# A change to a kernel

A Trainium2 kernel in raw Bass. Each change is traced through the code before it is run; then its result is given, and at the end why.

## The inputs

From the reference program:

~~~python
D_MODEL = 1024
BATCH = 1
SEQ = 256
DEPTH = 1
NORM_EPS = 1e-6
D_FF = 2816
ATTN_HEAD_DIM = 64
ATTN_HEADS_PER_GROUP = 4
ATTN_GROUPS = ((128, 1), (512, 4), (2048, 16))
N_ATTN_GROUPS = 3
ATTN_WIDTH = N_ATTN_GROUPS * ATTN_HEADS_PER_GROUP * ATTN_HEAD_DIM
ATTN_OUT_WIDTH = ATTN_HEADS_PER_GROUP * ATTN_HEAD_DIM
ROPE_THETA = 500000.0
ROPE_DIM = ATTN_HEAD_DIM // 4
RWKV_HEAD_DIM = 64
RWKV_WIDTH = D_MODEL
RWKV_HEADS = RWKV_WIDTH // RWKV_HEAD_DIM
DECAY_LORA = 64
ICLR_LORA = 64
GATE_LORA = 160
RWKV_GN_EPS = 64e-5
RWKV_STREAM = 3 * RWKV_WIDTH + DECAY_LORA + ICLR_LORA + GATE_LORA
IN_COLS = 3 * ATTN_WIDTH + RWKV_STREAM + 2 * D_MODEL
DEPTH_2 = 2
CHUNK = 64
Q_BLOCK = 128
HEAD_DIM = 64
D_MIX = D_MODEL
A_HEADS = 6
A_LEFT_CHUNKS = 8
A_REL_MAX = 128
A_NUM_REL = CHUNK + A_REL_MAX
B_HEADS = 5
IDX_HEADS = 8
IDX_DIM = 32
TOPK_MAX = 256
C_HEADS = 5
C_Q_RANK = 384
C_KV_RANK = 256
C_NOPE = 64
C_ROPE = 32
C_V = 64
ROPE_THETA_2 = 10000.0
EPS = 1e-6
NEG = -1e30
def setup_inputs(seed=0):
    out = dict(first_inputs(seed))
    for name, value in second_inputs(seed + 1).items():
        if name != "x":
            out[name + "_2"] = value
    return out
def setup_inputs(seed=0):
    import zlib
    import numpy as np
    out = dict(_drawn_inputs(seed))
    spreads = {}
    factors = {'rwkv_w2': 8.0,
     'rwkv_ln_b': 3.312,
     'ffn1_norm_2': 2.746,
     'a_rel_bias_2': 3.902,
     'c_q_norm_2': 8.0,
     'c_kv_norm_2': 8.0,
     'ffn2_norm_2': 4.004,
     'final_norm_2': 2.843}
    for name, (base, spread) in spreads.items():
        noise = np.random.default_rng([zlib.crc32(name.encode()), seed]).standard_normal(out[name].shape)
        drawn = base * np.exp(spread * noise) if base else spread * noise
        out[name] = jnp.asarray(drawn.astype(out[name].dtype))
    for name, factor in factors.items():
        out[name] = (out[name] * factor).astype(out[name].dtype)
    return out
~~~

## The kernel

This version passes the check below. Parts that the changes do not touch are left out, as marked.

~~~python
from contextlib import ExitStack
import itertools
import math
import numpy as np
import concourse.bass as bass
from concourse import mybir
F32 = mybir.dt.float32
F32R = mybir.dt.float32r
ALU = mybir.AluOpType
ACT = mybir.ActivationFunctionType
AX = mybir.AxisListType.X
D = 1024
# ... lines 13 to 121 left out
def const_table():
# ... lines 123 to 125 left out
    at = 0
    def put(name, a):
        nonlocal at
        a = np.asarray(a, np.float32).reshape(128, -1)
        cols[name] = (at, a.shape[1])
        parts.append(a)
        at += a.shape[1]
# ... lines 133 to 139 left out
    put("i64", t == s)
    def lower(k):
        return (s >> (k + 1) == t >> (k + 1)) & ((s >> k) % 2 == 1) & ((t >> k) % 2 == 0)
    def upper(k):
        return (s >> (k + 1) == t >> (k + 1)) & ((s >> k) % 2 == 0) & ((t >> k) % 2 == 1)
    put("m0t", upper(0))
# ... lines 146 to 152 stand in the diff
        inv = np.power(f(theta), -(np.arange(half, dtype=f) * f(2.0 / d))).astype(f)
        ang = (np.arange(256, dtype=f)[:, None] * inv[None, :]).astype(f)
        sh = lambda a: a.reshape(2, 128, half).transpose(1, 0, 2)
        return sh(np.cos(ang)), sh(np.sin(ang))
# ... lines 157 to 161 left out
    for tt in range(2):
# ... lines 163 to 172 left out
    at, out = 0, {}
# ... lines 174 to 177 left out
class Marks:
    def __init__(self, nc, ctx):
        self.nc, self.ctx = nc, ctx
        self.sem, self.by, self.n, self.at, self.freer = {}, {}, {}, {}, {}
        self.real = False
        self.had = {}
    def add(self, name, by=1):
# ... lines 185 to 190 left out
    def sig(self, name, *keys):
        self.n[name] += self.by[name]
        for k in keys:
            self.at[name][k] = self.n[name]
            if k[0] == "free":
                self.freer[k[1]] = name
        return self.sem[name], self.by[name]
    def mark(self, name, key):
        self.at[name][key] = self.n[name]
    def last(self, name):
        return name, self.n[name]
    def freed(self, tile):
        return tile is not None and (self.freer.get(tile, "dve"), ("free", tile))
    def due(self, eng, *tokens):
        out = {}
        for t in tokens:
            if not t:
                continue
            name, key = t
            if isinstance(key, int):
                v = key
            elif self.real:
                v = self.at[name][key]
            else:
                v = self.at[name].get(key, 0)
            if self.had.get((eng, name), 0) < v:
                self.had[eng, name] = v
                out[name] = (self.sem[name], v)
        return list(out.values())
class Dry:
    def then_inc(self, *a):
        return self
    def wait_ge(self, *a):
        return self
    def matmul(self, *a, **k):
        return self
    def transpose(self, *a, **k):
        return self
    def activation(self, *a, **k):
        return self
    def tensor_tensor(self, *a, **k):
        return self
# ... lines 233 to 248 left out
    def max(self, *a, **k):
        return self
# ... lines 251 to 254 left out
class Slots:
    def __init__(self, idx):
        self.free = [(i, None) for i in idx]
        self.at = {}
    def take(self, key):
        assert self.free, key
        self.at[key] = self.free.pop(0)
    def give(self, key):
        self.free.append((self.at[key][0], key))
def staggered(gens, depth):
    gens = iter(gens)
    live = []
    while True:
        if len(live) < depth:
            g = next(gens, None)
            if g is not None:
# ... lines 271 to 284 left out
    for _ in main:
        next(side, 0)
    for _ in side:
        pass
class Order:
# ... lines 290 to 298 left out
        self.bank = Slots(range(8))
# ... lines 300 to 315 left out
        for _ in range(3):
# ... lines 317 to 331 left out
        for _ in parts:
            pass
    def do(self, *step):
        if step[:5] in self.blanks and self.bank.free:
            self.steps.append(("fill", self.blanks.pop(step[:5])) + self.bank.free[0])
        self.steps.append(step)
        ready = self.ready
        for eng, us in PACE.get(step[0], ()):
            self.now[eng] = max(self.now[eng], ready) + us
            ready = self.now[eng] + HOP
        if step[0] != "split":
            self.ready = ready
    def woven(self, steady, rest, *chains):
# ... lines 345 to 348 left out
        while live:
            able = [c for c in live if not c[2]]
            if not able:
                idle += 1
                assert idle < 4, "every chain waits for another"
# ... lines 354 to 384 left out
        after = {2: self.lead_from, 3: self.lead_from, 4: self.last_from}.get(self.chunks[i][4], ())
# ... lines 386 to 402 left out
    def take(self, *key):
        i = self.number[key]
        while self.n_split <= i:
            self.feed_split()
        return i
    def feed(self):
        while self.n_split < len(self.chunks) and not any(
# ... lines 410 to 412 left out
        self.used.add(i)
        self.feed()
    def room(self, n):
        while len(self.bank.free) < n:
            yield 1
    def turn(self, tile, *step):
        self.bank.take(tile)
        self.do(*step)
        self.bank.give(tile)
    def turn_half(self, s, tt):
        for k in (0, 2, 4, 6):
            self.turn(("x", s, tt, k), "turn_x", s, tt, k)
    def tile(self, s, name, j, width, keys, nk, outs, lead=False):
        yield from self.room(2)
        for tt in range(2):
            self.bank.take((name, s, j, tt))
        n = len(keys)
        ids = {}
        order = [(h, kk, tt) for h in range(n) for kk in range(nk) for tt in range(2)]
        if lead:
            order.sort(key=lambda t: t[2])
        for x, (h, kk, tt) in enumerate(order):
            if h not in ids:
                ids[h] = self.take(*keys[h])
            use = [ids[h]] if (h, kk, tt) == max((t for t in order if t[0] == h), key=order.index) else []
            k = h * nk + kk
            self.do("proj", s, name, j, k, tt, ids[h], nk, width, k == 7, use)
            self.used.update(use)
            if k == 7:
                for step in outs:
                    self.do(step, s, name, j, width, tt)
                self.bank.give((name, s, j, tt))
            if lead and (k, tt) == (5, 0):
                self.turn_half(s, 1)
                self.feed()
            elif use and not lead:
                self.feed()
            if tt == 1 and not lead:
                if n > 1:
                    self.pump()
                if x < len(order) - 1:
                    yield 1
        if lead:
            self.mark("norm", s)
        yield 1
# ... lines 458 to 498 left out
        for tt in range(2):
# ... lines 500 to 531 left out
    def ffn(self, s, which):
        for _ in self.tile(s, "gh", 0, 512, [(which, "gh", 0), (which, "gh", 1)], 4, ["gh_silu"], lead=True):
# ... lines 534 to 540 left out
        for _ in self.tile(s, "gh", 1, 512, [(which, "gh", 2), (which, "gh", 3)], 4, ["gh_mul"]):
# ... lines 542 to 579 left out
    def mix1(self, s):
        for _ in self.tile(s, "qkv", 0, 512, [("mix1", "qkv", 0), ("mix1", "qkv", 1)], 4, ["proj_out"], lead=True):
# ... lines 582 to 584 left out
        for _ in self.shift(s, ("l", 0), ("mix1", "lora", 0), 2, 128):
            pass
        for _ in self.shift(s, ("l", 1), ("mix1", "lora", 1), 1, 128):
            pass
        self.do("lora_act", s)
        for j in range(1, 5):
            keys = [("mix1", "qkv", 2 * j), ("mix1", "qkv", 2 * j + 1)] if j < 4 else [("mix1", "qkv", 8)]
            for _ in self.tile(s, "qkv", j, 512 if j < 4 else 256, keys, 8 // len(keys), ["proj_out"]):
# ... lines 593 to 595 left out
        S, PT, st = self.slots["S1"], self.slots["P1"], self.slots["st1"]
# ... lines 597 to 643 left out
        for tt in range(2):
# ... lines 645 to 658 left out
        for tt in range(2):
# ... lines 660 to 677 left out
    def rwkv(self, s):
# ... lines 679 to 714 left out
        def group(g):
            G = g // 2
            def splits(n):
                for _ in range(n * (g > 5 and self.n_split <= self.number["mix1", "wo", 0])):
                    self.pump()
            def one(step, *a):
                self.bank.take((step, g) + a)
# ... lines 722 to 727 stand in the diff
            while ("k", G) not in ready:
                yield 1
            yield from self.room(2)
# ... lines 731 to 777 left out
            for hh in range(2):
                self.bank.give(("M", g, hh))
            self.mark("front", g)
            fronts.give(g)
# ... lines 782 to 818 stand in the diff
            for q in range(2):
                self.bank.take(("RP", g, q))
# ... lines 821 to 869 left out
        assert 2 not in (wholes.at[6][0], wholes.at[7][0])
    def mix2(self, s, l):
# ... lines 872 to 876 left out
        for _ in proj(0):
# ... lines 878 to 882 left out
        S, PT, st = self.slots["S", s], self.slots["P", s], self.slots["st", s]
# ... lines 884 to 1061 left out
        units = [unit(kind, h, tt, n) for kind, n in (("a", 6), ("c", 5), ("b", 5)) for tt in range(2) for h in range(n)]
        self.woven(products(), .5, outs(), index(), latent(), sparse(), near(), *units)
def build(nc, stages, x_in, wall, consts, rows, lorap, ebias, out):
# ... lines 1065 to 1067 left out
    P = Order(stages)
    offs = np.cumsum([0] + [128 * c[3] for c in P.chunks])
    with ExitStack() as ctx:
        M = Marks(nc, ctx)
# ... lines 1072 to 1075 left out
        def sb(name, shape, dt=F32):
            return ctx.enter_context(nc.sbuf_tensor(name, shape, dt))
        X = sb("X", [128, 2, 1024])
# ... lines 1079 to 1085 left out
        still = sb("still", [128, 256], F32R)
        small = sb("small", [128, 84])
        early = [None] * 6
# ... lines 1089 to 1095 stand in the diff
                if i == 3:
                    over.enter_context(nc.sbuf_tensor("between", [128, 3504], F32))
                early[i] = over.enter_context(nc.sbuf_tensor(f"early{i}", [128, 2048], F32R))
        arena = sb("arena", [128, NA])
        PS = ctx.enter_context(nc.psum_tensor("PS", [128, 8, 512], F32))
        def con(name):
            a, w = ctab[name]
            return C[:, a:a + w]
        def col(name, j):
            a, _ = clay[name]
# ... lines 1106 to 1109 left out
            def take(self, *shape):
                n = int(np.prod(shape))
                a = arena[:, self.at:self.at + n]
                self.at += n
                assert self.at <= NA, self.at
                if len(shape) == 1:
                    return a
                names = "abcde"[:len(shape)]
                return a.rearrange(f"p ({' '.join(names)}) -> p {' '.join(names)}",
                                   **{n_: s_ for n_, s_ in zip(names, shape)})
# ... lines 1120 to 1122 left out
        u2 = lambda t: t.rearrange("p (a k) -> p a k", a=2)
        u4 = lambda t: t.rearrange("p (u k) -> p u k", u=4)
        flat = lambda t: t.rearrange("p a b -> p (a b)")
        xn = GATE[:, 0, :].rearrange("p (t d) -> p t d", t=2)
        sp = Space(NA - 3072)
# ... lines 1128 to 1132 left out
        sp = Space()
# ... lines 1134 to 1143 left out
        sp = Space(rbase)
        KZV = [None, {q: sp.take(2, 256) for q in "kvr"}]
        class Front:
            def __init__(self):
                self.lw, self.Lc, self.ta, self.sq, self.kk, self.kt = [sp.take(256) for _ in range(6)]
                self.Pi, self.iP, self.Px = [sp.take(256) for _ in range(3)]
                self.kp, self.bt, self.wide, self.rk = self.lw, self.Lc, self.sq, self.sq
                self.st = sp.take(4)
        class Whole:
            def __init__(self):
# ... lines 1154 to 1160 stand in the diff
                                             (arena[:, sp.at:sp.at + 192], arena[:, sp.at + 192:sp.at + 320],
                                              arena[:, sp.at + 320:sp.at + 512])]
                self.Dm, self.DT = sp.take(4, 64), sp.take(4, 64)
                self.W1 = arena[:, sp.at:sp.at + 512].rearrange("p (u k) -> p u k", u=4)
# ... lines 1165 to 1168 left out
        FR, WH = [Front() for _ in range(2)], [Whole() for n in range(3)]
        sp.at = max(sp.at, end1)
        KZV[0] = {q: sp.take(2, 256) for q in "kvr"}
        LW, z = sp.take(1024), sp.take(2, 257)
        sp = Space()
        PJ = sp.take(2, 2376)
        VA = sp.take(2, 6, 65)
        sp = Space(5536)
# ... lines 1177 to 1195 left out
        VALUES = {"a": VA, "b": VB, "c": VC}
        HEADS = {"a": (0, 6, 16), "b": (384, 5, 22), "c": (704, 5, 27)}
# ... lines 1198 to 1203 stand in the diff
            return P.slots[kind].at[key][0]
        def before(kind, key):
            return P.slots[kind].at[key][1]
# ... lines 1207 to 1214 left out
        def sums(tt, nn, again=0):
# ... lines 1216 to 1319 left out
        def tensor_program(e):
# ... lines 1321 to 1366 left out
            def gu(s, m, i):
                hi, lo = whi[slot_of(i)], wlo[slot_of(i)]
                for g in range(2):
# ... lines 1370 to 1372 left out
                    for k in range(8):
# ... lines 1374 to 1378 left out
                        p = e.matmul(b[:, 0:256], lo[:, c0:c0 + 128], xh[:, k, :], start=False, stop=(k == 7),
                                     skip_group_check=True)
# ... lines 1381 to 1447 left out
                tile, nb = ("at", hh, tt, b0), min(4, 3 * (tt + 1) - b0)
# ... lines 1449 to 1496 left out
            def r_wide(s, g):
                for t in due(bank_free(("r_wide", g)), ("dve", ("wide", g))):
                    e.wait_ge(*t)
                turn(bank(("r_wide", g)), 0, FR[slot("front", g)].wide).then_inc(*M.sig("pe", ("wide", g)))
            def r_vb(s, g):
# ... lines 1502 to 1505 left out
                turn(b, 256, FR[slot("front", g)].bt).then_inc(*M.sig("pe", ("vb", g)))
            def r_ka(s, g):
# ... lines 1508 to 1511 left out
                turn(b, 256, WH[slot("whole", g)].AR[:, 0, :]).then_inc(*M.sig("pe", ("ka", g)))
# ... lines 1513 to 1530 left out
                p.then_inc(*M.sig("pe", ("pairs", g)))
            def units():
# ... lines 1533 to 1590 stand in the diff
                for t in due(bank_free(("RP", g, 0)), bank_free(("RP", g, 1)), ("act", ("w", g))):
                    e.wait_ge(*t)
                for c, tr, tp in ((2, 0, 1), (1, 0, 2), (3, 1, None)):
# ... lines 1594 to 1600 stand in the diff
                            c0 = tt * 128 + hh * 64
                            p = e.matmul(b[h, tp * 64:tp * 64 + 64], W_.W1[ps, u, 0:64], W_.B[ps, c0:c0 + 64],
                                         start=True, stop=True)
                p.then_inc(*M.sig("pe", ("rp", g)))
            def r_yp(s, g):
                W_ = WH[slot("whole", g)]
# ... lines 1607 to 1627 stand in the diff
                b = bank(("YP", g, q))
                for t in due(("dve", ("Ph", g)), ("dve", ("ST", g, c - 1))):
                    e.wait_ge(*t)
                for hh in range(2):
                    h = slice(64 * hh, 64 * hh + 64)
# ... lines 1633 to 1643 left out
            def r_var(s, g):
                for t in due(bank_free(("r_var", g)), ("act", ("sq2", g))):
                    e.wait_ge(*t)
                head_sums(bank(("r_var", g)), WH[slot("whole", g)].K).then_inc(*M.sig("pe", ("var", g)))
# ... lines 1648 to 1654 left out
            def r_turn2(s, g):
                for t in due(bank_free(("r_turn2", g)), ("dve", ("wide2", g))):
                    e.wait_ge(*t)
                turn(bank(("r_turn2", g)), 0, WH[slot("whole", g)].B).then_inc(*M.sig("pe", ("wide2", g)))
# ... lines 1659 to 1778 left out
        def scalar_program(e):
            due = lambda *t: M.due("act", *t)
            COLS = ("ident", ("c",))
            copy = ACT.Copy
# ... lines 1783 to 1870 left out
            def in2_out(s, name, j, w, tt):
# ... lines 1872 to 1877 left out
                elif j in (2, 3):
                    c0, h = ((768, slice(0, 2)), (1088, slice(2, 5)))[j - 2]
                    e.activation(PJ[:, tt, c0:c0 + 320], b[:, 0:320], copy).then_inc(*M.sig("act", ("bqk", s, j, tt)))
# ... lines 1881 to 1885 left out
            def shift_copy(s, sid, n, w):
                for t in due(("pe", ("shift", sid)), ("pool", ("z0",)), z_free(sid)):
                    e.wait_ge(*t)
                e.activation(z[0:w, 0:n, 1:257], bank(sid).rearrange("p (n t) -> p n t", n=2)[0:w, 0:n, :], copy).then_inc(
# ... lines 1890 to 1896 left out
            def att_qk(s, j):
# ... lines 1898 to 1901 left out
                e.activation(qT[:, j, :], b[:, 0:256], copy).then_inc(*M.sig("act", ("qk0", j)))
                e.activation(kT[:, j, :], b[:, 256:512], copy).then_inc(*M.sig("act", ("qk", j), ("free", tile)))
# ... lines 1904 to 1909 left out
            def att_turn(s, hh, tt, b0):
                tile, u, nb = ("at", hh, tt, b0), (hh, tt), min(4, 3 * (tt + 1) - b0)
# ... lines 1912 to 1914 left out
                e.activation(PTb[slot("P1", u)][:, b0 * 128:(b0 + nb) * 128], bank(tile)[:, 0:nb * 128], copy).then_inc(
# ... lines 1916 to 1918 left out
            def turn_merged(s, k, tt):
# ... lines 1920 to 1922 left out
                e.activation(yh[:, k:k + 2, tt * 128:(tt + 1) * 128],
                             bank(tile)[:, 0:256].rearrange("p (k t) -> p k t", k=2), copy).then_inc(
                    *M.sig("act", ("mgh", k, tt)))
            def r_tanh(s, g):
# ... lines 1927 to 1939 left out
                e.activation(F_.lw, F_.lw, copy, scale=0.5 * DECAY, bias=0.5 * DECAY).then_inc(
                    *M.sig("act", ("lw", g)))
            def r_exp(s, g):
# ... lines 1943 to 1947 left out
                e.activation(u4(F_.Px)[:, :, 1:64], u4(F_.Lc)[:, :, 0:63], ACT.Exp).then_inc(*M.sig("act", ("Px", g)))
            def r_vb(s, g):
# ... lines 1950 to 1952 left out
                e.activation(W_.st[:, 24:28].unsqueeze(2), u4(F_.Pi)[:, :, 63:64], copy).then_inc(
                    *M.sig("act", ("pc", g)))
                for t in due(("pe", ("vb", g))):
                    e.wait_ge(*t)
                e.activation(W_.VB, bank(("r_vb", g)), copy).then_inc(*M.sig("act", ("vb", g), ("free", ("r_vb", g))))
            def r_ka(s, g):
                W_, b = WH[slot("whole", g)], bank(("r_ka", g))
# ... lines 1960 to 1984 stand in the diff
                    e.wait_ge(*t)
                for q in range(2):
                    e.activation(y[:, :, q, :], u2(bank(("YP", g, q))[:, 0:128]), copy).then_inc(
                        *M.sig("act", ("ys", g), ("free", ("YP", g, q))))
            def r_sq(s, g):
# ... lines 1990 to 1992 left out
                e.activation(W_.K, W_.yc, ACT.Square).then_inc(*M.sig("act", ("sq2", g)))
            def r_fin(s, g):
                for t in due(("dve", ("fin", g))):
                    e.wait_ge(*t)
                e.activation(yh[:, g, :], WH[slot("whole", g)].y, copy).then_inc(*M.sig("act", ("yh", g)))
# ... lines 1998 to 2005 left out
            def lat_scale(s):
                for i, (c0, w, buf) in enumerate(latent):
                    for t in due(("pool", ("latr", s, i))):
                        e.wait_ge(*t)
                    e.activation(buf[:, 1, :], PJ[:, 1, c0:c0 + w], copy, scale=small[:, 2 * i + 1:2 * i + 2]).then_inc(
# ... lines 2011 to 2014 left out
            def latent_up(s, nm, tt, n, cw, i, end):
# ... lines 2016 to 2026 left out
                e.activation(o, b, copy).then_inc(*M.sig("act", tile, ("free", tile)))
            def turned(tile, o, *toks):
# ... lines 2029 to 2031 left out
                e.activation(o, u2(bank(tile))[0:w], copy).then_inc(*M.sig("act", tile, ("free", tile)))
            def turn_c(s, j):
                turned(("tc", s, j), CQK[0:96, j, :, :], ("pe", (("ixs", s, 0),)), ("pe", (("ixs", s, 1),)))
            def bias8(s):
                for t in due((f"bias{stages[s][1]}", ("eb",))):
                    e.wait_ge(*t)
                e.activation(EB, EB, copy, scale=8.0).then_inc(*M.sig("act", ("bias8", s)))
# ... lines 2039 to 2044 left out
            def turn_ik(s):
                for t in due(("pe", (("ik", s),))):
                    e.wait_ge(*t)
                e.activation(IKT, bank(("ik", s))[:, 0:256], copy).then_inc(*M.sig("act", ("ik", s), ("free", ("ik", s))))
# ... lines 2049 to 2054 left out
            def ix_sum(s, tt):
# ... lines 2056 to 2058 left out
                e.activation(SC[tt], bank(tile)[:, 0:128 * (tt + 1)], copy).then_inc(
# ... lines 2060 to 2088 left out
        def vector_program(e):
# ... lines 2090 to 2268 left out
            def merge(s, tt):
                for nn in range(2):
                    tile = ("wout", s, 2 * tt + nn)
                    o, g0 = [GATE[:, tt, c0 + nn * 512:c0 + nn * 512 + 512] for c0 in (1024, 0)]
# ... lines 2273 to 2293 left out
            def r_scan(s, g):
# ... lines 2295 to 2297 left out
                e.tensor_tensor_scan(F_.Lc, con("rst"), F_.lw, 0.0, ALU.mult, ALU.add).then_inc(
# ... lines 2299 to 2304 left out
            def r_key(s, g):
# ... lines 2306 to 2311 left out
                e.tensor_copy(u4(F_.wide), F_.st.unsqueeze(2).to_broadcast([128, 4, 64])).then_inc(
# ... lines 2313 to 2338 left out
            def r_scaled_r(g, F_, AR, r3):
                for t in due(("dve", ("mix", ("r", g // 2)))):
                    e.wait_ge(*t)
                e.tensor_tensor(AR[:, 1, :], r3, F_.Pi, ALU.mult).then_inc(*M.sig("dve", ("R", g)))
                e.scalar_tensor_tensor(F_.rk, r3, col("rk", g), F_.kp, ALU.mult, ALU.mult).then_inc(
                    *M.sig("dve", ("rk", g)))
            def r_bonus(s, g):
# ... lines 2346 to 2348 left out
                e.tensor_tensor(WH[slot("whole", g)].bv, v3, bank(("r_bonus", g))[:, 0:256], ALU.mult).then_inc(
                    *M.sig("dve", ("bv", g), ("free", ("r_bonus", g))))
            def r_masks(s, g):
# ... lines 2352 to 2355 left out
                for hh in range(2):
                    e.tensor_tensor(W_.T[:, hh, :, :, :].rearrange("p a t k -> p (a t) k"), u4(bank(("M", g, hh))), mar,
                                    ALU.mult).then_inc(*M.sig("dve", ("T", g), ("free", ("M", g, hh))))
            def r_dt(s, g):
# ... lines 2360 to 2396 stand in the diff
                b0, b1 = bank(("RP", g, 0)), bank(("RP", g, 1))
                for t in due(("pe", ("rp", g))):
                    e.wait_ge(*t)
                e.tensor_tensor(W_.Ph[:, 0, :], b1[:, 128:192], i64, ALU.add).then_inc(*M.sig("dve", ("Ph1", g)))
                e.tensor_tensor(W_.RB[:, 0:3:2, :], b1[:, 0:128].rearrange("p (c k) -> p c k", c=2), R[:, 1:4:2, :],
                                ALU.add).then_inc(*M.sig("dve", ("RB1", g), ("free", ("RP", g, 1))))
                e.tensor_tensor(W_.Ph[:, 1, :], b0[:, 64:128], i64, ALU.add).then_inc(*M.sig("dve", ("Ph2", g)))
                e.tensor_tensor(W_.RB[:, 1, :], b0[:, 0:64], R[:, 2, :], ALU.add).then_inc(
# ... lines 2405 to 2409 left out
                e.tensor_scalar(W_.ST[:, c, :], bank(("YP", g, q))[:, 128 + tt * 64:192 + tt * 64],
                                W_.st[:, 24 + c:25 + c], None, ALU.mult).then_inc(*M.sig("dve", ("ST", g, c)))
# ... lines 2412 to 2420 left out
                e.tensor_scalar(WH[slot("whole", g)].st[:, 4:8], bank(("r_var", g))[:, 0:4], 1.0 / 64, 64e-5, ALU.mult,
                                ALU.add).then_inc(*M.sig("dve", ("var", g), ("free", ("r_var", g))))
            def r_wide2(s, g):
# ... lines 2424 to 2426 left out
                e.tensor_copy(u4(W_.B), W_.st[:, 4:8].unsqueeze(2).to_broadcast([128, 4, 64])).then_inc(
# ... lines 2428 to 2549 left out
        def gpsimd_program(e):
# ... lines 2551 to 2574 left out
            def sumsq2(s, tt, nn):
                n, part = sums(tt, nn, 1), sums(tt, nn, 2)
# ... lines 2577 to 2618 left out
                e.tensor_scalar(F_.kp, F_.ta, 1.0, halved("ka", g), ALU.subtract, ALU.mult).then_inc(
                    *M.sig("pool", ("kp0", g)))
# ... lines 2621 to 2677 left out
        def _(e):
            sync_program(e)
        @block.tensor
        def _(e):
            tensor_program(e)
        @block.scalar
        def _(e):
            scalar_program(e)
        @block.vector
        def _(e):
            vector_program(e)
        @block.gpsimd
        def _(e):
# ... lines 2691 to 2694 left out
def kernel(**inputs):
    import concourse.bacc as bacc
    from concourse.bass_utils import run_bass_kernel_spmd
    I = {k: np.asarray(v) for k, v in inputs.items()}
# ... lines 2699 to 2705 left out
    def block(c):
        who, what, j, w, _ = c
# ... lines 2708 to 2746 left out
    at = 0
# ... lines 2748 to 2752 left out
    ctab, consts, _ = const_table()
    cols = consts[:, ctab["cols"][0]:sum(ctab["cols"])]
    def put(name, v, at=0):
        a, w = clay[name]
        n = v.size // 128
        cols[:, a + at:a + at + n] = v.reshape(n, 128).T
# ... lines 2759 to 2789 left out
~~~

## The check

Each version is built for the chip and then run in the instruction-level simulator with its race detector on. The run must end, and the outputs must be finite and agree with the reference within bounds. A version can fail by a data race, a semaphore race, a deadlock, NaN or inf, wrong values, a read of memory that it has not written, or a refusal by the build. The simulator fills memory that was never written with NaN and refuses most reads of bytes that still belong to an earlier tile.

## Change 1, to the kernel above

~~~diff
--- before.py
+++ after.py
@@ -146,7 +146,7 @@
     put("bones", p[:, None] // 64 == p[None, :] // 64)
     put("rst", np.tile(np.arange(64) > 0, (128, 4)))
     for k in range(1, 6):
-        put(f"m{k}", lower(k))
+        put(f"m{k}", np.tile(lower(k), (1, 2)))
     f = np.float32
     def tables(theta, d):
         half = d // 2
@@ -722,6 +722,12 @@
                 self.do(step, s, g, *a)
             def free(step, *a):
                 self.bank.give((step, g) + a)
+            def pair(step, *a):
+                for tt in range(2):
+                    self.bank.take((step, g) + a + (tt,))
+                self.do(step, s, g, *a)
+                for tt in range(2):
+                    self.bank.give((step, g) + a + (tt,))
             while not fronts.free:
                 yield 1
             fronts.take(g)
@@ -782,37 +788,34 @@
             yield 1
             self.do("r_dt", s, g)
             yield 1
-            yield from self.room(1)
-            one("r_dm0")
-            free("r_dm0")
-            yield from self.room(1)
-            one("r_g0")
-            free("r_g0")
+            yield from self.room(2)
+            pair("r_dm0")
+            yield from self.room(2)
+            pair("r_g0")
             yield 1
             for k in range(1, 6):
                 self.do("r_xz", s, g, k)
-                yield from self.room(1)
-                one("r_x", k)
+                yield from self.room(2)
+                for tt in range(2):
+                    self.bank.take(("r_x", g, k, tt))
+                self.do("r_x", s, g, k)
                 yield 1
                 self.do("r_xc", s, g, k)
-                free("r_x", k)
-                yield 1
-                yield from self.room(2)
-                if k < 5:
-                    self.bank.take(("Dd", g, k))
-                self.bank.take(("Dt", g, k))
+                for tt in range(2):
+                    self.bank.give(("r_x", g, k, tt))
+                yield 1
+                yield from self.room(1 + (k < 5))
+                for tt in range(1 + (k < 5)):
+                    self.bank.take(("Dd", g, k, tt))
                 self.do("r_d", s, g, k)
                 yield 1
                 self.do("r_dd", s, g, k)
                 splits(2 * (k == 5))
-                if k < 5:
-                    free_d = ("Dd", g, k)
-                    self.bank.give(free_d)
-                self.bank.give(("Dt", g, k))
-                yield 1
-            yield from self.room(1)
-            one("r_w")
-            free("r_w")
+                for tt in range(1 + (k < 5)):
+                    self.bank.give(("Dd", g, k, tt))
+                yield 1
+            yield from self.room(2)
+            pair("r_w")
             yield 1
             yield 1
             yield from self.room(2)
@@ -1089,7 +1092,7 @@
         with nc.sbuf_tensor("below5", [128, 2048], F32), nc.sbuf_tensor("early5", [128, 2048], F32R) as early[5]:
             pass
         GATE = sb("GATE", [128, 2, 2048])
-        NA = 22400
+        NA = 22384
         with ExitStack() as over:
             over.enter_context(nc.sbuf_tensor("below", [128, 5536], F32))
             for i in range(5):
@@ -1154,7 +1157,7 @@
                 self.AR = sp.take(2, 256)
                 self.V, self.B, self.K = [sp.take(256) for _ in range(3)]
                 self.VB = arena[:, sp.at - 768:sp.at - 256]
-                self.AG = sp.take(2, 2, 2, 64)
+                self.AG = sp.take(4, 2, 64)
                 self.y, self.yc = arena[:, sp.at - 512:sp.at - 256], arena[:, sp.at - 256:sp.at]
                 self.T = sp.take(2, 2, 2, 128)
                 self.RB, self.Ph, self.ST = [t.rearrange("p (c k) -> p c k", k=64) for t in
@@ -1198,6 +1201,16 @@
         latent = ((1704, 384, LQ), (2088, 256, LK))
         def bank(tile):
             return PS[:, P.bank.at[tile][0], :]
+        def both(*tile):
+            a, b = sorted(P.bank.at[tile + (tt,)][0] for tt in range(2))
+            return a, b
+        def banks(*tile):
+            a, b = both(*tile)
+            return PS[:, a:b + 1:b - a, :]
+        def freed(*tile):
+            return [("free", tile + (tt,)) for tt in range(2)]
+        def both_free(*tile):
+            return [bank_free(tile + (tt,)) for tt in range(2)]
         def bank_free(tile):
             return M.freed(P.bank.at[tile][1])
         def slot(kind, key):
@@ -1533,58 +1546,59 @@
                 for hh in range(2):
                     for tt in range(2):
                         for q in range(2):
-                            yield hh, tt, 2 * hh + tt, slice(64 * q, 64 * q + 64)
+                            c = 1 - q if tt else q
+                            yield hh, tt, 2 * tt + hh, slice(64 * q, 64 * q + 64), slice(64 * c, 64 * c + 64)
             def r_dm0(s, g):
-                b, DT = bank(("r_dm0", g)), WH[slot("whole", g)].DT
-                for t in due(bank_free(("r_dm0", g)), ("dve", ("DT", g, 0))):
-                    e.wait_ge(*t)
-                for hh, tt, u, ps in units():
-                    p = e.matmul(b[ps, u * 64:(u + 1) * 64], DT[ps, u, :], con("i64")[ps], start=True, stop=True)
+                b, DT = both("r_dm0", g), WH[slot("whole", g)].DT
+                for t in due(*both_free("r_dm0", g), ("dve", ("DT", g, 0))):
+                    e.wait_ge(*t)
+                for hh, tt, u, ps, cs in units():
+                    p = e.matmul(PS[ps, b[tt], hh * 64:hh * 64 + 64], DT[cs, u, :], con("i64")[cs], start=True, stop=True)
                 p.then_inc(*M.sig("pe", ("dm0", g)))
             def r_g0(s, g):
-                b, W_ = bank(("r_g0", g)), WH[slot("whole", g)]
-                for t in due(bank_free(("r_g0", g)), ("act", ("vb", g)), ("dve", ("T", g))):
-                    e.wait_ge(*t)
-                for hh, tt, u, ps in units():
+                b, W_ = both("r_g0", g), WH[slot("whole", g)]
+                for t in due(*both_free("r_g0", g), ("act", ("vb", g)), ("dve", ("T", g))):
+                    e.wait_ge(*t)
+                for hh, tt, u, ps, cs in units():
                     c0 = tt * 128 + hh * 64
-                    p = e.matmul(b[ps, u * 64:(u + 1) * 64], W_.T[ps, hh, 1, tt, 0:64], W_.V[ps, c0:c0 + 64],
+                    p = e.matmul(PS[cs, b[tt], hh * 64:hh * 64 + 64], W_.T[ps, hh, 1, tt, 0:64], W_.V[ps, c0:c0 + 64],
                                  start=True, stop=True)
                 p.then_inc(*M.sig("pe", ("g0", g)))
             def some(t, k, v):
                 return t.rearrange("p (a two b) -> p a two b", two=2, b=1 << k)[:, :, v, :]
             def r_x(s, g, k):
-                b, W_ = bank(("r_x", g, k)), WH[slot("whole", g)]
-                for t in due(bank_free(("r_x", g, k)), ("act", ("Dm0", g)), k > 1 and ("dve", ("Dm", g, k - 1))):
-                    e.wait_ge(*t)
-                for hh, tt, u, ps in units():
-                    p = e.matmul(b[ps, u * 32:(u + 1) * 32], W_.T[ps, hh, 0, tt, 0:64], some(W_.Dm[ps, u, :], k, 0),
-                                 start=True, stop=True)
+                b, W_ = both("r_x", g, k), WH[slot("whole", g)]
+                for t in due(*both_free("r_x", g, k), ("act", ("Dm0", g)), k > 1 and ("dve", ("Dm", g, k - 1))):
+                    e.wait_ge(*t)
+                for hh, tt, u, ps, cs in units():
+                    p = e.matmul(PS[cs, b[tt], hh * 32:hh * 32 + 32], W_.T[ps, hh, 0, tt, 0:64],
+                                 some(W_.Dm[ps, u, :], k, 0), start=True, stop=True)
                 p.then_inc(*M.sig("pe", ("x", g, k)))
             def r_d(s, g, k):
                 W_ = WH[slot("whole", g)]
                 X = W_.X[k % 2]
                 if k < 5:
-                    b = bank(("Dd", g, k))
-                    for t in due(bank_free(("Dd", g, k)), ("dve", ("Xc", g, k))):
-                        e.wait_ge(*t)
-                    for hh, tt, u, ps in units():
-                        p = e.matmul(b[ps, u * 32:(u + 1) * 32], W_.DT[ps, u, :], some(X[ps, u, :], k, 0), start=True,
-                                     stop=True)
+                    b, tiles = both("Dd", g, k), both_free("Dd", g, k)
+                else:
+                    b, tiles = (P.bank.at["Dd", g, k, 0][0],), [bank_free(("Dd", g, k, 0))]
+                for t in due(*tiles, ("dve", ("Xc", g, k))):
+                    e.wait_ge(*t)
+                if k < 5:
+                    for hh, tt, u, ps, cs in units():
+                        p = e.matmul(PS[ps, b[tt], hh * 32:hh * 32 + 32], W_.DT[cs, u, :], some(X[cs, u, :], k, 0),
+                                     start=True, stop=True)
                     p.then_inc(*M.sig("pe", ("Dd", g, k)))
-                b = bank(("Dt", g, k))
-                for t in due(bank_free(("Dt", g, k)), ("dve", ("Xc", g, k))):
-                    e.wait_ge(*t)
-                for hh, tt, u, ps in units():
-                    p = e.matmul(b[ps, u * 32:(u + 1) * 32], X[ps, u, :], some(W_.DT[ps, u, :], k, 1), start=True,
-                                 stop=True)
+                for hh, tt, u, ps, cs in units():
+                    p = e.matmul(PS[cs, b[0], 64 + u * 32:96 + u * 32], X[cs, u, :], some(W_.DT[cs, u, :], k, 1),
+                                 start=True, stop=True)
                 p.then_inc(*M.sig("pe", ("Dt", g, k)))
             def r_w(s, g):
-                b, W_ = bank(("r_w", g)), WH[slot("whole", g)]
-                for t in due(bank_free(("r_w", g)), ("act", ("g0", g)), ("act", ("ka", g)), ("dve", ("DT", g, 5))):
-                    e.wait_ge(*t)
-                for hh, tt, u, ps in units():
-                    p = e.matmul(b[ps, u * 128:(u + 1) * 128], W_.DT[ps, u, :],
-                                 W_.AG[ps, hh, tt, :, :].rearrange("p a k -> p (a k)"), start=True, stop=True)
+                b, W_ = both("r_w", g), WH[slot("whole", g)]
+                for t in due(*both_free("r_w", g), ("act", ("g0", g)), ("act", ("ka", g)), ("dve", ("DT", g, 5))):
+                    e.wait_ge(*t)
+                for hh, tt, u, ps, cs in units():
+                    p = e.matmul(PS[ps, b[tt], hh * 128:hh * 128 + 128], W_.DT[cs, u, :],
+                                 W_.AG[cs, u, :, :].rearrange("p a k -> p (a k)"), start=True, stop=True)
                 p.then_inc(*M.sig("pe", ("w", g)))
             def r_rp(s, g):
                 W_ = WH[slot("whole", g)]
@@ -1594,7 +1608,7 @@
                     q, tt = c % 2, c // 2
                     b, ps = bank(("RP", g, q)), slice(64 * q, 64 * q + 64)
                     for hh in range(2):
-                        u, h = 2 * hh + tt, slice(64 * hh, 64 * hh + 64)
+                        u, h = 2 * tt + hh, slice(64 * hh, 64 * hh + 64)
                         p = e.matmul(b[h, tr * 64:tr * 64 + 64], W_.W1[ps, u, 0:64], W_.T[ps, hh, 0, tt, 64:128],
                                      start=True, stop=True)
                         if tp:
@@ -1607,21 +1621,18 @@
                 for t in due(bank_free(("YP", g, 0)), bank_free(("YP", g, 1)), ("act", ("w", g)), ("act", ("ka", g))):
                     e.wait_ge(*t)
                 for tt in range(2):
-                    for hh in range(2):
-                        for q in range(2):
-                            b, ps, h = bank(("YP", g, q)), slice(64 * q, 64 * q + 64), slice(64 * hh, 64 * hh + 64)
-                            u, v = 2 * hh + tt, slice(tt * 128 + hh * 64, tt * 128 + hh * 64 + 64)
-                            o = b[h, tt * 64:tt * 64 + 64]
-                            e.matmul(o, W_.W1[ps, u, 64:128], W_.T[ps, hh, 0, tt, 64:128], start=(tt == 0), stop=False,
-                                     skip_group_check=True)
-                            e.matmul(o, W_.V[ps, v], W_.T[ps, hh, 1, tt, 64:128], start=False, stop=False,
-                                     skip_group_check=True)
-                            if (tt, q) == (1, 1):
-                                continue
-                            o = b[h, 128 + tt * 64:192 + tt * 64]
-                            e.matmul(o, W_.B[ps, v], W_.W1[ps, u, 64:128], start=False, stop=False,
-                                     skip_group_check=True)
-                            p = e.matmul(o, W_.K[ps, v], W_.V[ps, v], start=False, stop=False, skip_group_check=True)
+                    for part in range(4):
+                        for hh in range(2):
+                            for q in range(2):
+                                b, ps, h = bank(("YP", g, q)), slice(64 * q, 64 * q + 64), slice(64 * hh, 64 * hh + 64)
+                                u, v = 2 * tt + hh, slice(tt * 128 + hh * 64, tt * 128 + hh * 64 + 64)
+                                if part > 1 and (tt, q) == (1, 1):
+                                    continue
+                                o = b[h, 128 * (part // 2) + tt * 64:128 * (part // 2) + tt * 64 + 64]
+                                wide, R = W_.W1[ps, u, 64:128], W_.T[ps, hh, :, tt, 64:128]
+                                x, y = ((wide, R[:, 0, :]), (W_.V[ps, v], R[:, 1, :]), (W_.B[ps, v], wide),
+                                        (W_.K[ps, v], W_.V[ps, v]))[part]
+                                p = e.matmul(o, x, y, start=(tt == 0 and part == 0), stop=False, skip_group_check=True)
                 p.then_inc(*M.sig("pe", ("yp", g)))
             def r_s(s, g, c):
                 q, tt, W_ = c % 2, c // 2, WH[slot("whole", g)]
@@ -1960,25 +1971,27 @@
                 for t in due(("pe", ("ka", g))):
                     e.wait_ge(*t)
                 e.activation(W_.K, b[:, 0:256], copy).then_inc(*M.sig("act", ("K", g)))
-                e.activation(W_.AG[:, :, :, 0, :].rearrange("p h t k -> p t h k"),
-                             b[:, 256:512].rearrange("p (t h k) -> p t h k", t=2, h=2), copy).then_inc(
-                    *M.sig("act", ("ka", g), ("free", ("r_ka", g))))
+                e.activation(W_.AG[:, 0:2, 0, :], u2(b[:, 256:384]), copy).then_inc(*M.sig("act", ("ka0", g)))
+                for q in range(2):
+                    ps, cs = slice(64 * q, 64 * q + 64), slice(64 - 64 * q, 128 - 64 * q)
+                    e.activation(W_.AG[cs, 2:4, 0, :], u2(b[ps, 384:512]), copy).then_inc(
+                        *M.sig("act", ("ka", g), *[("free", ("r_ka", g))] * q))
             def r_dm0(s, g):
                 for t in due(("pe", ("dm0", g))):
                     e.wait_ge(*t)
-                e.activation(WH[slot("whole", g)].Dm, u4(bank(("r_dm0", g))[:, 0:256]), copy).then_inc(
-                    *M.sig("act", ("Dm0", g), ("free", ("r_dm0", g))))
+                e.activation(u2(flat(WH[slot("whole", g)].Dm)), banks("r_dm0", g)[:, :, 0:128], copy).then_inc(
+                    *M.sig("act", ("Dm0", g), *freed("r_dm0", g)))
             def r_g0(s, g):
                 for t in due(("pe", ("g0", g))):
                     e.wait_ge(*t)
-                e.activation(WH[slot("whole", g)].AG[:, :, :, 1, :],
-                             bank(("r_g0", g))[:, 0:256].rearrange("p (h t k) -> p h t k", h=2, t=2), copy).then_inc(
-                    *M.sig("act", ("g0", g), ("free", ("r_g0", g))))
+                e.activation(WH[slot("whole", g)].AG[:, :, 1, :].rearrange("p (t h) k -> p t h k", t=2),
+                             banks("r_g0", g)[:, :, 0:128].rearrange("p t (h k) -> p t h k", h=2), copy).then_inc(
+                    *M.sig("act", ("g0", g), *freed("r_g0", g)))
             def r_w(s, g):
                 for t in due(("pe", ("w", g))):
                     e.wait_ge(*t)
-                e.activation(WH[slot("whole", g)].W1, u4(bank(("r_w", g))), copy).then_inc(
-                    *M.sig("act", ("w", g), ("free", ("r_w", g))))
+                e.activation(u2(flat(WH[slot("whole", g)].W1)), banks("r_w", g)[:, :, 0:256], copy).then_inc(
+                    *M.sig("act", ("w", g), *freed("r_w", g)))
             def r_ys(s, g):
                 y = WH[slot("whole", g)].y.rearrange("p (t q k) -> p t q k", t=2, q=2)
                 for t in due(("pe", ("s", g, 3))):
@@ -2360,37 +2373,42 @@
                 W_ = WH[slot("whole", g)]
                 for t in due(("dve", ("T", g))):
                     e.wait_ge(*t)
-                for hh in range(2):
-                    e.tensor_tensor(W_.DT[:, 2 * hh:2 * hh + 2, :], W_.T[:, hh, 0, :, 0:64],
-                                    con("m0t").unsqueeze(1).to_broadcast([128, 2, 64]), ALU.mult).then_inc(
-                        *M.sig("dve", ("DT0", g)))
+                m0t = con("m0t").unsqueeze(1)
+                e.tensor_tensor(W_.DT[:, 0:2, :], W_.T[:, :, 0, 0, 0:64], m0t.to_broadcast([128, 2, 64]), ALU.mult
+                                ).then_inc(*M.sig("dve", ("DT0", g)))
+                for q in range(2):
+                    ps, cs = slice(64 * q, 64 * q + 64), slice(64 - 64 * q, 128 - 64 * q)
+                    e.tensor_tensor(W_.DT[cs, 2:4, :], W_.T[ps, :, 0, 1, 0:64], m0t[ps].to_broadcast([64, 2, 64]),
+                                    ALU.mult).then_inc(*M.sig("dve", ("DT0", g)))
                 for t in due(("dve", ("DT0", g))):
                     e.wait_ge(*t)
                 e.tensor_tensor(W_.DT, W_.DT, con("i64").unsqueeze(1).to_broadcast([128, 4, 64]), ALU.add).then_inc(*M.sig("dve", ("DT", g, 0)))
             def some(t, k, v):
-                return t.rearrange("p u (a two b) -> p u a two b", two=2, b=1 << k)[:, :, :, v, :]
-            def packed(tile, k):
-                return bank(tile)[:, 0:128].rearrange("p (u a b) -> p u a b", u=4, b=1 << k)
+                return flat(t).rearrange("p (t a two b) -> p t a two b", t=2, two=2, b=1 << k)[:, :, :, v, :]
+            def packed(t, k):
+                return t.rearrange("p t (a b) -> p t a b", b=1 << k)
             def r_xc(s, g, k):
                 X = WH[slot("whole", g)].X[k % 2]
-                m = con(f"m{k}").unsqueeze(1).to_broadcast([128, 4, 64])
+                m = con(f"m{k}").rearrange("p (a two b) -> p a two b", two=2, b=1 << k)[:, :, 0, :].unsqueeze(1)
                 for t in due(("pe", ("x", g, k)), ("pool", ("xz", g, k))):
                     e.wait_ge(*t)
-                e.tensor_tensor(some(X, k, 0), packed(("r_x", g, k), k), some(m, k, 0), ALU.mult).then_inc(
-                    *M.sig("dve", ("Xc", g, k), ("free", ("r_x", g, k))))
+                e.tensor_tensor(some(X, k, 0), packed(banks("r_x", g, k)[:, :, 0:64], k),
+                                m.to_broadcast([128, 2, 64 >> k, 1 << k]), ALU.mult).then_inc(
+                    *M.sig("dve", ("Xc", g, k), *freed("r_x", g, k)))
             def r_dd(s, g, k):
                 W_ = WH[slot("whole", g)]
                 if k < 5:
                     o = some(W_.Dm, k, 0)
                     for t in due(("pe", ("Dd", g, k))):
                         e.wait_ge(*t)
-                    e.tensor_tensor(o, o, packed(("Dd", g, k), k), ALU.add).then_inc(
-                        *M.sig("dve", ("Dm", g, k), ("free", ("Dd", g, k))))
+                    e.tensor_tensor(o, o, packed(banks("Dd", g, k)[:, :, 0:64], k), ALU.add).then_inc(
+                        *M.sig("dve", ("Dm", g, k)))
                 o = some(W_.DT, k, 1)
+                first = both("Dd", g, k)[0] if k < 5 else P.bank.at["Dd", g, k, 0][0]
                 for t in due(("pe", ("Dt", g, k))):
                     e.wait_ge(*t)
-                e.tensor_tensor(o, o, packed(("Dt", g, k), k), ALU.add).then_inc(
-                    *M.sig("dve", ("DT", g, k), ("free", ("Dt", g, k))))
+                e.tensor_tensor(o, o, packed(u2(PS[:, first, 64:192]), k), ALU.add).then_inc(
+                    *M.sig("dve", ("DT", g, k), ("free", ("Dd", g, k, 0)), *([("free", ("Dd", g, k, 1))] * (k < 5))))
             def r_rp(s, g):
                 W_ = WH[slot("whole", g)]
                 R, i64 = u4(W_.AR[:, 1, :]), con("i64")
~~~

### Trace

1. Hunks in order.
- Constants: `m1`..`m5` go from 64 to 128 columns each in the constant table.
- Order: a `pair` helper takes and gives two banks, keyed `(step, g, tt)`.
- Order body: `r_dm0`, `r_g0`, `r_x`, `r_w` take two banks. `Dd` takes two for k<5 and one for k=5. The separate `Dt` bank is gone.
- `NA` goes from 22400 to 22384.
- `AG` goes from (2,2,2,64) to (4,2,64).
- New `both`, `banks`, `freed`, `both_free`.
- Tensor queue: `units` gives u=2*tt+hh and a swapped half `cs` when tt=1. `r_dm0`, `r_g0`, `r_x`, `r_d`, `r_w` are rewritten, `r_rp` changes u, `r_yp` is reordered.
- Scalar queue: the `r_ka`, `r_dm0`, `r_g0`, `r_w` copies.
- Vector queue: `r_dt`, `r_xc`, `r_dd`.

2. Space. The constants grow by 5*64*4 = 1280 B per partition and the arena shrinks by 64 B. The total cannot be formed from the printed lines. `AG` stays at 512 elements. `take` asserts against `NA`, and the lines with the last takes are left out. Nothing printed is over the limit.

3. Bank keys. Does each `take` have its reader under the same name? `pair("r_dm0")` takes ("r_dm0",g,0) and ("r_dm0",g,1). `both("r_dm0", g)` appends `(tt,)`, so it finds the same keys. `Slots.at` keeps the entry after `give`. `freed` emits ("free", tile) under those keys, so `freer` finds them. Both banks are held together, so a and b differ. `PS[:, a:b+1:b-a, :]` with a=2, b=5 gives banks 2 and 5, two entries. Closed by `a, b = sorted(...)`.

4. Partition halves, tried with tt=1, q=0: ps=0:64, cs=64:128.
- `r_dm0`: DT[cs] with i64[cs], out at ps; Dm is therefore held by ps.
- `r_g0`: T[ps] with V[ps], out at cs; AG by cs.
- `r_x`: T[ps] with Dm[ps], out at cs; X by cs.
- `Dd`: DT[cs] with X[cs], out at ps, added to Dm by ps.
- `Dt`: X[cs] with DT[cs], out at cs, added to DT by cs.
- `r_w`: DT[cs] with AG[cs], out at ps; W1 by ps.
`r_rp` and `r_yp` read W1[ps, u] with u=2*tt+hh. The layout is consistent. The initial DT swap comes from `W_.DT[cs, 2:4, :]` reading `W_.T[ps, :, 0, 1, 0:64]`, and the AG swap from the two `r_ka` copies. The two SBUF inputs of the DT product both start at ps, so the Trainium skill's warning (VectorE) about two SBUF inputs in different quadrants does not apply.

5. Do two row tiles of the array write one bank and quadrant? For `r_x`, tt=0 has row q to column q in bank a; tt=1 has row q to column 1-q in bank b. Each bank and quadrant is fed by one row half. `Dd` pairs rows and columns the same way. `Dt` has X[cs] to cs, so row equals column, all in bank a, which matches the tt=0 `Dd` rows there. `r_yp` keeps rows q in bank q. No clash between row tiles.

6. Shapes. For k=1, `m` is 128 columns as (32,2,2); half 0 gives [128,32,2], broadcast to [128,2,32,2]. X flattened to 256 as t=2, a=32 gives [128,2,32,2]. `packed` on [128,2,64] gives a=32, b=2. For k=5, a is 2 everywhere and b is 32. `Dt` columns 64+u*32 cover 64 to 191, the slice `64:192`. Each VectorE instruction has one PSUM input. These fit.

7. `r_yp`. The `start` matmuls are tt=0, part 0, one for each (hh,q), hence the first in each bank and pair of quadrants. Later parts and tt=1 use other columns whose bits are clear, so their first write overwrites and the next adds. The last `p` is tt=1, part 3, hh=1, q=0, the last matmul issued. The sums are unchanged.

8. `r_ka` signals. `ka0` is one increment, then `ka` is raised twice, and `at` keeps the second value. `free` is attached only when q=1. `r_w` waits on the second value. Closed. `DT0` is signed three times, and the wait before the add uses the third.

9. `r_d` and `r_dd`, k=1, with banks a=2 and b=5 and the tensor semaphore at N beforehand. Eight matmuls write `PS[ps, b[tt], hh * 32:hh * 32 + 32]`, columns 0:64 of banks 2 and 5, and the last raises ("Dd",g,1) to N+1. With no wait between, eight more write `PS[cs, b[0], 64 + u * 32:96 + u * 32]`, columns 64:192 of bank 2, on both halves of the partitions; the last raises ("Dt",g,1) to N+2.

The vector queue runs `for t in due(("pe", ("Dd", g, k)))`, which passes at N+1, then reads `banks("Dd", g, k)[:, :, 0:64]`, that is bank 2 as well as bank 5, on all 128 partitions. Only afterwards does it wait for ("pe", ("Dt", g, k)).

Question: does anything hold the `Dt` matmuls until that read has ended? The only wait in `r_d` is `for t in due(*tiles, ("dve", ("Xc", g, k)))`, before the `Dd` matmuls, and Xc precedes the read. The read's own mark ("Dm",g,k) is next waited for in `r_x` at k+1. So the vector read of bank 2 is unordered with eight tensor writes into bank 2, in the same quadrants.

10. Are disjoint columns enough? The Trainium skill's PSUM page says not: a TensorE write and a VectorE read on one bank and quadrant collide whether they touch the same bytes or disjoint columns, and the hardware neither arbitrates nor stalls. It asks for semaphores by bank and quadrant. In the old code `Dt` had its own bank, so the vector read of `Dd` could overlap the `Dt` matmuls safely. The merge removed that separation and left the early wait in place.

11. Which trips? k=1 to 4 for every group g have both parts. At k=5 there is no `Dd` read, so that trip is clean. After `Dt` both banks are freed by the vector mark ("DT",g,k), after both reads, so reuse of the banks is ordered. X is also safe: `r_d` waits for Xc, and the pool's `xz` waits are in lines left out.

12. Could bit clearing damage `Dd`? `start=True` on `Dt` clears bits, not data, and `Dd` is not accumulated further. The values would be right if the accesses were kept apart, so wrong arithmetic is not the expected failure.

13. Ranking. The relayout, masks, keys and signals hold, and the space total is unknown but deliberately trimmed. The one fault is the shared bank: `Dt` matmuls written behind `Dd` into bank a while VectorE reads bank a after the `Dd` signal only. The order is missing on every schedule, from the first group at k=1. What remains open is whether the detector compares banks or only bytes; the columns are disjoint, and by bytes alone the version would pass. The forecast is a PSUM bank conflict.

Verdict before the run: it fails with a data race (chance of passing: 32 in 100).

### Result

The version failed with a data race.

~~~text
PsumBankConflict: PSUM bank conflict (core 0): DVE READ(PS) and the earlier PE WRITE(PS) both use PSUM bank 4, partitions 0-31, and nothing orders them: the earlier instruction is PE instruction #1997 and engine DVE is only synchronized with PE instructions through #1989.
Prior Instruction I-2872 :  PE Matmult out=[dt.float32@PS_set+2208:[[4096, 64], [1, 32]]] in=[dt.float32@arena_set+10186:[[22384, 64], [4, 16], [1, 2]], dt.float32@arena_set+10696:[[22384, 64], [1, 64]]] start_tensor_calc=True stop_tensor_calc=True tile_size=(64, 64) tile_position=(0, 0)  update:S[pe]++1
Current Instruction I-17100 : DVE TensorTensor wait:S[pe]>=170 out=[dt.float32@arena_set+9736:[[22384, 128], [4, 64], [1, 2]]] in=[dt.float32@arena_set+9736:[[22384, 128], [4, 64], [1, 2]], dt.float32@PS_set+2048:[[4096, 128], [512, 2], [1, 64]]] op=AluOpType.add  update:S[dve]++1
~~~

## Trying a fix

Step 9 found it at k=1: the message's PE #1997 is the last `Dt` matmul, at column 160 of bank 4. The DVE add, reading banks 4 and 5, is synchronized only through #1989, eight matmuls earlier. The read must wait for `Dt`; moving that wait keeps the merged bank.

~~~diff
--- before.py
+++ after.py
@@ -2400,5 +2400,5 @@
                 if k < 5:
                     o = some(W_.Dm, k, 0)
-                    for t in due(("pe", ("Dd", g, k))):
+                    for t in due(("pe", ("Dt", g, k))):
                         e.wait_ge(*t)
                     e.tensor_tensor(o, o, packed(banks("Dd", g, k)[:, :, 0:64], k), ALU.add).then_inc(
~~~

The wait now covers all sixteen matmuls of `r_d` before VectorE reads either bank. Those matmuls need no result of this read, so no cycle of waits arises. Later users of the banks wait for `DT`, signalled after both reads. No count or space changes, and the second `due` merely returns nothing for k below 5. The remaining risk is a later fault hidden by this stop, in `r_w`, `r_yp` or left-out lines. Chance of passing: 85 in 100.

The patched version passed the check.

The pass confirms that waiting for `Dt` before the read ends the conflict, and the check reported no second fault; it was not run on a chip. The patch cures the fault and keeps the merged bank. It gives up the overlap of the `Dm` add with the `Dt` matmuls.

## Why change 1 failed

The deciding rule is order by bank and quadrant, which both the message and the Trainium skill's PSUM page give. Before the change, `b = bank(("Dt", g, k))` kept those writes out of the bank that the early read used. A chip would be harmed when the accesses overlap (not run): the skill gives `PSUM_COLLISION` and mostly wrong read data.

The trace in hindsight. The forecast was right and for the real cause. Step 9 decided it, and step 10 supplied the bank-and-quadrant rule.

Step 7 has one false statement: "Later parts and tt=1 use other columns whose bits are clear". Part 1 at tt=0 uses the columns of part 0, since `128 * (part // 2)` is 0 for both; it adds there. The sums still hold.

The doubt in step 13, whether the detector compares banks or only bytes, is settled: it reported accesses to disjoint columns of one bank. Step 11's word on X rested partly on left-out pool lines. The space total in steps 2 and 13 rested on left-out lines too; the build accepted it, and the patched version, with the same sizes, passed.

To carry over. When two matmul groups are merged into one PSUM bank, check that no engine reads the first group's columns on the first group's signal while the second group's writes to that bank and quadrant are unordered with that read.
